# A change to a kernel

A Trainium2 kernel in Tile. Each change is traced through the code before it is run; then its result is given, and at the end why.

## The reference

~~~python
import numpy as np
def setup_inputs():
    B, S, D = 8, 8192, 512
    return {
        "x": np.random.randn(B, S, D).astype(np.float32),
        "lengths": np.random.randint(16, S, size=(B,)).astype(np.int64),
        "w": np.random.randn(D, D).astype(np.float32),
    }
def reference(x, lengths, w):
    B, S, D = x.shape
    pos = np.arange(S)[None, :, None]
    mask = (pos < lengths[:, None, None]).astype(np.float32)
    masked = x * mask
    cs = np.cumsum(masked, axis=1)
    midpoints = (lengths // 2).clip(0)
    b_idx = np.arange(B)
    mid_features = cs[b_idx, midpoints, :]
    return np.matmul(mid_features[:, None, :], w).squeeze(1).astype(np.float32)
import numpy as _np_drawn
_drawn = setup_inputs
def setup_inputs():
    _np_drawn.random.seed(118111574)
    return _drawn()
~~~

## The kernel

This version passes the check below.

~~~python
from contextlib import ExitStack
import concourse.bass as bass
import concourse.tile as tile
from concourse import mybir
from concourse._compat import with_exitstack
F32 = mybir.dt.float32
I32 = mybir.dt.int32
ALU = mybir.AluOpType
AX = mybir.AxisListType
P = 128
@with_exitstack
def kernel_body(
    ctx: ExitStack,
    tc: tile.TileContext,
    x: bass.AP,
    lengths: bass.AP,
    w: bass.AP,
    out: bass.AP,
):
    nc = tc.nc
    ctx.enter_context(nc.allow_non_contiguous_dma(reason="lengths"))
    ctx.enter_context(nc.allow_low_precision(reason="whole numbers below 2**24"))
    B, S, D = x.shape
    U = 8
    KC = D // P
    R = 3
    UB = S // U
    TOP, HEAD = 64, 256
    PARTS = 2
    FB = B // PARTS
    FU, BU = FB * (HEAD - TOP) // P, FB * TOP // P
    HU = HEAD // U
    C = -(-B * (S // 2 // U + 1 - HU) // P)
    FAR = 1 << 17
    IDLE = 2
    xu = x.rearrange("b (q u) d -> (b q) (u d)", u=U)
    lens_words = lengths.tensor.reshape([B]).bitcast(I32).ap().rearrange("(o t) -> o t", o=1)
    ctx.enter_context(tc.tile_critical(no_gpsimd_drain=True))
    def sb(name, shape, dt=F32):
        return ctx.enter_context(nc.sbuf_tensor(name, shape, dt))
    def ps(name, shape):
        return ctx.enter_context(nc.psum_tensor(name, shape, F32))
    def sem(name):
        return tc.alloc_semaphore(name)
    xt = sb("xt", [P, R, U * D])
    wt = sb("wt", [P, KC, D])
    lens = sb("lens", [1, 2 * B], I32)
    xb = sb("xb", [P, PARTS, BU * D])
    none = sb("none", [1, B])
    l16 = sb("l16", [1, B], I32)
    l2 = sb("l2", [1, B], I32)
    mm_ = sb("mm_", [1, B])
    row = sb("row", [1, 2 * (B + 1)])
    row2 = sb("row2", [1, 2 * B])
    up_i = sb("up_i", [1, 1], I32)
    count = sb("count", [1, 1], I32)
    zero = sb("zero", [1, D], mybir.dt.bfloat16)
    ones = sb("ones", [1, P])
    p4 = sb("p4", [P, 1], I32)
    at_i = sb("at_i", [P, C], I32)
    v_i = sb("v_i", [P, C * U], I32)
    r_i = sb("r_i", [P, FU + BU, FB], I32)
    h_f = sb("h_f", [P, FB], I32)
    off = sb("off", [P, FB])
    r_f = sb("r_f", [P, FU + BU, FB])
    v_f = sb("v_f", [P, C * U])
    z = sb("z", [P, C, B + 2])
    ge = sb("ge", [P, C, B + 1])
    idx = sb("idx", [P, C], I32)
    early = sb("early", [P, C, U, B])
    wc = sb("wc", [P, C, U * B])
    ww = sb("ww", [P, (R * U + PARTS * BU) * B])
    now = sb("now", [P, R], I32)
    told_i = sb("told_i", [1, 1], I32)
    fold_i = sb("fold_i", [P, B], I32)
    fold_m = sb("fold_m", [P, B], I32)
    fold = sb("fold", [P, B])
    s_sb = sb("s_sb", [P, D])
    mf_sb = sb("mf_sb", [P, KC, B])
    o_sb = sb("o_sb", [P, D // 2])
    s_ps = ps("s_ps", [P, D])
    mf_ps = ps("mf_ps", [P, KC * B])
    o_ps = ps("o_ps", [P, P])
    bc_ps = ps("bc_ps", [P, D])
    b2_ps = ps("b2_ps", [P, D])
    idle_ps = ps("idle_ps", [P, D])
    s_full = [sem(f"full{k}") for k in range(R)]
    s_back = [sem(f"back{k}") for k in range(PARTS)]
    s_w = [sem(f"w{k}") for k in range(3)]
    s_front = [sem(f"front{k}") for k in range(PARTS)]
    s_len, s_out, s_pool, s_dve, s_pe, s_done, s_wr, s_rdy, s_act, s_now, s_two, s_zero = (
        sem(n) for n in ("len", "out", "pool", "dve", "pe", "done", "wr", "rdy", "act", "now", "two", "zero"))
    END = "gather_end"
    HALVES = [slice(0, D // 2), slice(D // 2, D)]
    QUARTERS = [slice(0, D // 2, 2), slice(1, D // 2, 2), slice(2 * P, 3 * P), slice(3 * P, D)]
    W_AT = (0, 2, 3)
    def weights_of(s):
        return ww[:, s * U * B:(s + 1) * U * B]
    def weights_by_rows(at, n):
        return ww[:, at * B:(at + n) * B].rearrange("p (u b) -> p u b", b=B)
    def ring(eng, name, left, body):
        for s in range(R):
            with nc.body(f"{name}_0_{s}", valid_engines=[eng.engine]):
                eng.br_cmp(left, s, f"{name}_1_{s}", f"{name}_end", "IS_GT")
            with nc.body(f"{name}_1_{s}", valid_engines=[eng.engine]):
                body(s)
                if s == R - 1:
                    eng.reg_sub(left, left, R)
                eng.br(f"{name}_0_{(s + 1) % R}")
    def sync(sp):
        left = sp.alloc_register("left_sp")
        full = sp.alloc_register("full_sp")
        have = sp.alloc_register("have_sp")
        sp.reg_mov(full, 16)
        sp.reg_mov(have, 1)
        sp.wait_ge(s_dve, marks["front"])
        sp.load(left, count[:])
        sp.wait_ge(s_zero, 1)
        for f in range(PARTS):
            sp.wait_ge(s_front[f], 16)
            sp.sem_inc(s_rdy, 1)
        sp.br("sy_0_0")
        def relay(s):
            sp.wait_ge(s_wr, have)
            sp.wait_ge(s_full[s], full)
            sp.sem_inc(s_rdy, 1)
            sp.reg_add(have, have, 1)
            if s == R - 1:
                sp.reg_add(full, full, 16)
        ring(sp, "sy", left, relay)
        with nc.body("sy_end", valid_engines=[sp.engine]):
            sp.wait_ge(s_dve, marks["out"])
            store(sp, 0)
            sp.br(END)
    def scalar(act):
        act.memzero(xt[:, 1:, FU * D:]).then_inc(s_zero, 1)
        left = act.alloc_register("left_act")
        turn = act.alloc_register("turn_act")
        act.load(left, count[:])._wait_ge(s_dve, marks["count"])
        act.reg_sub(left, left, R)
        act.reg_mov(turn, R)
        act.wait_ge(s_dve, marks["w0"])
        for s in range(R):
            if s > 0:
                act.wait_ge(s_done, s)
            act.copy(out=weights_of(s), in_=wc[:, s]).then_inc(s_wr, 1)
        act.wait_ge(s_dve, marks["table"])
        act.br("ac_0_0")
        def weigh(s):
            act.wait_ge(s_done, turn)
            c = act.snap(turn)
            act.copy(out=now[:, s:s + 1], in_=idx[:, bass.ds(c, 1)]).then_inc(s_now, 1)
            act.wait_ge(s_dve, marks["w"])
            act.copy(out=weights_of(s), in_=wc[:, bass.ds(c, 1)].rearrange("p c e -> p (c e)"),
                     ).then_inc(s_wr, 1)
            act.reg_add(turn, turn, 1)
        ring(act, "ac", left, weigh)
        with nc.body("ac_end", valid_engines=[act.engine]):
            act.wait_ge(s_pe, 3)
            act.copy(out=s_sb[64:], in_=s_ps[64:]).then_inc(s_act, 1)
            act.wait_ge(s_pe, 5)
            for j in range(2):
                act.copy(out=o_sb[64:64 + B, j * P:(j + 1) * P],
                         in_=o_ps[64 + 32 * j:64 + 32 * j + B, :P]).then_inc(s_act, 1)
            act.wait_ge(s_act, 3)
            store(act, 1)
            act.br(END)
    def store(eng, g):
        eng.dma_start(out=out[:, HALVES[g]], in_=o_sb[64 * g:64 * g + B]).then_inc(s_out, 16)
    def gpsimd(pool):
        pool.iota(v_i[:], pattern=[[P * U, C], [1, U]], base=HEAD, channel_multiplier=0)
        pool.iota(r_i[:, FU:], pattern=[[2, BU], [-(BU // 2), FB]], base=0,
                  channel_multiplier=BU // 2).then_inc(s_pool, 1)
        pool.wait_ge(s_pool, 1)
        for k in range(4):
            pool.iota(at_i[32 * k:32 * k + 32], pattern=[[P, C]],
                      base=64 * (k % 2) + 8 * (k // 2) + 63 * 8 * k,
                      channel_multiplier=16).then_inc(s_pool, 1)
        pool.wait_ge(s_pool, 5)
        pool.iota(r_i[:, :FU], pattern=[[2, FU], [-(FU // 2), FB]], base=2 * TOP,
                  channel_multiplier=FU // 2)
        pool.iota(fold_i[:], pattern=[[-1, B]], base=P, channel_multiplier=1).then_inc(s_pool, 1)
        def fetch(to, units, at, n, full):
            pool.indirect_dma_start(
                out=to, out_offset=None, in_=units,
                in_offset=bass.IndirectOffsetOnAxis(ap=at, axis=0),
                bounds_check=n - 1, oob_is_err=False).then_inc(full, 16)
        left = pool.alloc_register("left_pool")
        pool.wait_ge(s_dve, marks["count"])
        pool.load(left, count[:])
        pool.wait_ge(s_dve, marks["idx"])
        pool.br("gp_b_0")
        for c in range(R):
            if c > 0:
                with nc.body(f"gp_a_{c}", valid_engines=[pool.engine]):
                    pool.br_cmp(left, c, f"gp_b_{c}", "gp_end", "IS_GT")
            with nc.body(f"gp_b_{c}", valid_engines=[pool.engine]):
                if c > 0:
                    pool.wait_ge(s_done, c)
                fetch(xt[:, c], xu, now[:, c:c + 1], B * UB, s_full[c])
                if c == R - 1:
                    pool.iota(told_i[:], pattern=[[0, 1]], base=0, channel_multiplier=0,
                              ).then_inc(s_two, 1)
                    pool.reg_sub(left, left, R)
                pool.br(f"gp_a_{c + 1}" if c + 1 < R else "gp_0_0")
        def gather(s):
            pool.sem_inc(s_now, -1)._wait_ge(s_now, 1)
            fetch(xt[:, s], xu, now[:, s:s + 1], B * UB, s_full[s])
        ring(pool, "gp", left, gather)
        with nc.body("gp_end", valid_engines=[pool.engine]):
            pool.sem_inc(s_two, 1)
            for f in range(PARTS):
                pool.dma_start(out=xb[:, f], in_=x[FB * f:FB * (f + 1), :TOP].rearrange(
                    "b (q u) d -> q b (u d)", u=BU)).then_inc(s_back[f], 16)
            pool.dma_start(out=wt[:, :2], in_=w[HALVES[0]].rearrange("(p k) d -> p k d", k=2),
                           ).then_inc(s_w[0], 16)
            for k in (2, 3):
                pool.dma_start(out=wt[:, k], in_=w[QUARTERS[k]]).then_inc(s_w[k - 1], 16)
            pool.drain()
            pool.wait_ge(s_out, 32)
            pool.br(END)
    marks = {}
    done = [0]
    def vector(dve):
        def step(do, *args, wait=True, **kw):
            if done[0] and wait:
                dve.wait_ge(s_dve, done[0])
            do(*args, **kw).then_inc(s_dve, 1)
            done[0] += 1
        def fill(t, value):
            step(dve.memset, t, float(value), wait=False)
        def mark(name):
            marks[name] = done[0]
        tt = dve.tensor_tensor
        ts = dve.tensor_scalar
        stt = dve.scalar_tensor_tensor
        fill(ones[:], 1)
        fill(zero[:], 0)
        fill(none[:], 0)
        fill(row[:, :1], 0)
        fill(row[:, B + 1:B + 2], HU)
        fill(row[:, 2 * B + 1:], FAR)
        mark("ones")
        dve.wait_ge(s_len, 16)
        step(ts, out=l16[:], in0=lens[:, ::2], scalar1=4, scalar2=None,
             op0=ALU.logical_shift_right)
        step(stt, out=mm_[:], in0=l16[:], scalar=float(1 - HU), in1=none[:], op0=ALU.add,
             op1=ALU.max)
        step(dve.tensor_tensor_scan, out=row[:, 1:B + 1], data0=ones[:, :B], data1=mm_[:],
             initial=0.0, op0=ALU.mult, op1=ALU.add)
        step(ts, out=row[:, B + 2:2 * B + 1], in0=mm_[:, :B - 1], scalar1=-1.0, scalar2=float(UB),
             op0=ALU.mult, op1=ALU.add)
        mark("row")
        dve.wait_ge(s_pool, 1)
        step(ts, out=p4[:], in0=r_i[:, FU, :1], scalar1=2, scalar2=None,
             op0=ALU.logical_shift_right)
        dve.wait_ge(s_pool, 5)
        step(stt, out=z[:, :, 0], in0=p4[:].to_broadcast((P, C)), scalar=-63.0, in1=at_i[:],
             op0=ALU.mult, op1=ALU.add)
        step(ts, out=up_i[:], in0=row[:, B:B + 1], scalar1=1.0, scalar2=float(P - 1), op0=ALU.max,
             op1=ALU.add)
        step(ts, out=count[:], in0=up_i[:], scalar1=7, scalar2=None, op0=ALU.logical_shift_right)
        mark("count")
        dve.wait_ge(s_pe, 1)
        def over(t, a, n):
            return t.unsqueeze(1).to_broadcast((P, a, n))
        starts, jumps = bc_ps[:, :B + 1], bc_ps[:, B + 1:2 * B + 2]
        def table(to, a, e, k):
            n = e - a
            step(tt, out=ge[:, a:e], in0=z[:, a:e, :1].to_broadcast((P, n, B + 1)),
                 in1=over(starts, n, B + 1), op=ALU.is_ge)
            step(tt, out=z[:, a:e, 1:], in0=ge[:, a:e], in1=over(jumps, n, B + 1), op=ALU.mult)
            step(dve.tensor_reduce, out=to, in_=z[:, a:e, :k], axis=AX.X, op=ALU.add)
        table(now[:], 0, R, B + 1)
        mark("idx")
        step(ts, out=l2[:], in0=lens[:, ::2], scalar1=1, scalar2=None, op0=ALU.logical_shift_right)
        step(stt, out=row2[:, :B], in0=l2[:], scalar=1.0, in1=lens[:, ::2], op0=ALU.add,
             op1=ALU.min)
        step(stt, out=row2[:, B:2 * B], in0=row[:, :B], scalar=float(U), in1=row2[:, :B],
             op0=ALU.mult, op1=ALU.add)
        mark("row2")
        fill(ww[:], 0)
        dve.wait_ge(s_pool, 6)
        step(ts, out=h_f[:], in0=r_i[:, FU], scalar1=FB - 1, scalar2=None, op0=ALU.bitwise_and)
        step(ts, out=off[:], in0=h_f[:], scalar1=0, scalar2=float(FAR), op0=ALU.not_equal,
             op1=ALU.mult)
        step(stt, out=r_f[:], in0=r_i[:], scalar=0.5, in1=over(off[:], FU + BU, FB),
             op0=ALU.mult, op1=ALU.add)
        dve.wait_ge(s_pe, 2)
        rows, ends = b2_ps[:, :B], b2_ps[:, B:2 * B]
        def static(at, n, f, u):
            mine = slice(FB * f, FB * (f + 1))
            step(tt, out=weights_by_rows(at, n)[:, :, mine], in0=r_f[:, u:u + n],
                 in1=over(rows[:, mine], n, FB), op=ALU.is_lt, wait=(at == U))
        for f in range(PARTS):
            static((f + 1) * U, FU, f, 0)
        for f in range(PARTS):
            static(R * U + f * BU, BU, f, FU)
        mark("front")
        step(stt, out=v_f[:], in0=z[:, 0, :1].to_broadcast((P, C * U)), scalar=float(U),
             in1=v_i[:], op0=ALU.mult, op1=ALU.add)
        def weights(a, e):
            n = e - a
            step(tt, out=early[:, a:e].rearrange("p c u b -> p (c u) b"),
                 in0=v_f[:, a * U:e * U].unsqueeze(2).to_broadcast((P, n * U, B)),
                 in1=over(ends, n * U, B), op=ALU.is_lt)
            step(tt, out=wc[:, a:e].rearrange("p c (u b) -> p c u b", b=B), in0=early[:, a:e],
                 in1=ge[:, a:e, :B].unsqueeze(2).to_broadcast((P, n, U, B)), op=ALU.mult)
        weights(0, R)
        mark("w0")
        table(idx[:, R:], R, C, B + 2)
        mark("table")
        step(ts, out=fold_m[:], in0=fold_i[:], scalar1=31, scalar2=None, op0=ALU.bitwise_and)
        step(ts, out=fold[:], in0=fold_m[:], scalar1=0, scalar2=None, op0=ALU.is_equal)
        dve.wait_ge(s_two, 1)
        weights(R, C)
        mark("w")
        dve.wait_ge(s_pe, 3)
        step(dve.tensor_copy, out=s_sb[:64], in_=s_ps[:64])
        mark("s")
        dve.wait_ge(s_pe, 4)
        step(dve.tensor_copy, out=mf_sb[:].rearrange("p k m -> p (k m)"), in_=mf_ps[:])
        mark("mf")
        dve.wait_ge(s_pe, 5)
        for j in range(2):
            step(dve.tensor_copy, out=o_sb[:B, j * P:(j + 1) * P], in_=o_ps[32 * j:32 * j + B, :P],
                 wait=False)
        mark("out")
        dve.br(END)
    def tensor(pe):
        def add(to, j, weights, rows):
            return pe.matmul(to[32 * j:32 * j + weights.shape[1], :rows.shape[1]], lhsT=weights,
                             rhs=rows, start=False, stop=False, skip_group_check=True,
                             tile_position=(0, 32 * j))
        def clear(to, width):
            pe.matmul(to[:, :width], lhsT=zero[:, :P], rhs=zero[:, :width], start=True, stop=False,
                      skip_group_check=True)
        def idle():
            for _ in range(IDLE):
                pe.matmul(idle_ps[:FB], lhsT=r_f[:, 0, :], rhs=ge[:, 0, :1].to_broadcast((P, D)),
                          start=True, stop=True, skip_group_check=True)
        def slabs(weights, rows, n):
            for u in range(n):
                mm = add(s_ps, u % 4, weights[:, u * B:(u + 1) * B], rows[:, u * D:(u + 1) * D])
            return mm
        with nc.body("pe_0", valid_engines=[pe.engine]):
            pe.wait_ge(s_dve, marks["ones"])
            for name, to, of in (("row", bc_ps, row), ("row2", b2_ps, row2)):
                pe.wait_ge(s_dve, marks[name])
                pe.matmul(to[:, :of.shape[1]], lhsT=ones[:], rhs=of[:], start=True, stop=True,
                          ).then_inc(s_pe, 1)
                if name == "row":
                    for at, width in ((s_ps, D), (mf_ps, KC * B)):
                        clear(at, width)
            pe.load(left, count[:])
            pe.reg_add(left, left, R)
            pe.br("pe_3_1")
        for s in range(R):
            with nc.body(f"pe_0_{s}", valid_engines=[pe.engine]):
                pe.br_cmp(left, s + 1, f"pe_1_{s}", f"pe_2_{s}", "IS_GT")
            with nc.body(f"pe_1_{s}", valid_engines=[pe.engine]):
                idle()
                pe.br(f"pe_2_{s}")
            with nc.body(f"pe_2_{s}", valid_engines=[pe.engine]):
                pe.br_cmp(left, s, f"pe_3_{s}", "pe_end", "IS_GT")
            with nc.body(f"pe_3_{s}", valid_engines=[pe.engine]):
                pe.sem_inc(s_rdy, -1)._wait_ge(s_rdy, 1)
                slabs(weights_of(s), xt[:, s], U).then_inc(s_done, 1)
                if s == R - 1:
                    pe.reg_sub(left, left, R)
                pe.br(f"pe_0_{(s + 1) % R}")
        with nc.body("pe_end", valid_engines=[pe.engine]):
            for f in range(PARTS):
                pe.wait_ge(s_back[f], 16)
                at = (R * U + f * BU) * B
                mm = slabs(ww[:, at:at + BU * B], xb[:, f], BU)
            mm.then_inc(s_pe, 1)
            for k, at in enumerate(QUARTERS):
                if k == 0:
                    pe.wait_ge(s_dve, marks["s"])
                    pe.wait_ge(s_act, 1)
                mm = pe.matmul(mf_ps[:, B * k:B * (k + 1)], lhsT=s_sb[:, at], rhs=fold[:],
                               start=False, stop=(k == KC - 1), skip_group_check=True)
            mm.then_inc(s_pe, 1)
            pe.wait_ge(s_dve, marks["mf"])
            clear(o_ps, P)
            for k in range(KC):
                if k in W_AT:
                    pe.wait_ge(s_w[W_AT.index(k)], 16)
                for j in range(4):
                    mm = add(o_ps, j, mf_sb[:, k], wt[:, k, j * P:(j + 1) * P])
            mm.then_inc(s_pe, 1)
            pe.br(END)
    programs = [(nc.vector, vector, "dv"), (nc.sync, sync, "sy"), (nc.scalar, scalar, "ac"),
                (nc.gpsimd, gpsimd, "gp")]
    for f in range(PARTS):
        nc.sync.dma_start(out=xt[:, f + 1, :FU * D], in_=x[FB * f:FB * (f + 1), TOP:HEAD].rearrange(
            "b (q u) d -> q b (u d)", u=FU)).then_inc(s_front[f], 16)
    nc.scalar.dma_start(out=lens[:], in_=lens_words).then_inc(s_len, 16)
    left = nc.tensor.alloc_register("left_pe")
    nc.tensor.br("pe_0")
    for eng, program, name in programs:
        eng.br(f"{name}_0")
    for eng, program, name in programs:
        with nc.body(f"{name}_0", valid_engines=[eng.engine]):
            program(eng)
    tensor(nc.tensor)
    nc.switch_bb(END)
_INS = ['x', 'lengths', 'w']
_OUTS = [((8, 512), 'float32')]
def kernel(**inputs):
    import numpy as _np
    import concourse.bacc as _bacc
    import concourse.tile as _tile
    from concourse import mybir as _mybir
    from concourse.bass_utils import run_bass_kernel_spmd as _run
    nc = _bacc.Bacc("TRN2", target_bir_lowering=False, num_devices=1)
    arrays, args = {}, []
    for name in _INS:
        a = _np.ascontiguousarray(inputs[name])
        if a.dtype.kind in "iu":
            a = a.astype(_np.int64)
        arrays[f"in_{name}_dram"] = a
        args.append(nc.dram_tensor(f"in_{name}_dram", a.shape, _mybir.dt.from_np(a.dtype), kind="ExternalInput").ap())
    for i, (shape, dtype) in enumerate(_OUTS):
        dt = _mybir.dt.from_np(_np.dtype(dtype))
        args.append(nc.dram_tensor(f"out_{i}_dram", shape, dt, kind="ExternalOutput").ap())
    with _tile.TileContext(nc) as tc:
        kernel_body(tc, *args)
    r = _run(nc, [arrays], core_ids=[0])
    got = tuple(r.results[0][f"out_{i}_dram"] for i in range(len(_OUTS)))
    return got[0]
~~~

## The check

Each version is built for the chip and then run in the instruction-level simulator with its race detector on. The run must end, and the outputs must be finite and agree with the reference within bounds. A version can fail by a data race, a semaphore race, a deadlock, NaN or inf, wrong values, a read of memory that it has not written, or a refusal by the build. The simulator fills memory that was never written with NaN and refuses most reads of bytes that still belong to an earlier tile. Tile gives a tile its slot at its first write; tiles of one tag take their slots in the order in which the code first writes them, while other ready work may be reordered; a deadlock over slots is found when the kernel is built. The race detector takes semaphore waits and drains, with what follows from them, as order. Queue order serves between TensorE's matmuls and transposes, except in the row-tile case below; on another engine it does not order a compute instruction's write after an earlier compute instruction's read, whatever the distance. It also counts as data races, when nothing orders them, two engines on one PSUM bank and 32-partition quadrant, reads included; two matmuls from different row tiles of one tiling mode into one bank and quadrant; and two Pool instructions in which different Q7 cores both read or both write the same 16 partitions, the cores being counted from each operand's start partition. A wait on an engine's compute instruction covers its earlier compute instructions. Most reads of SBUF or PSUM bytes last written under another tensor's name are refused, padding included.

## Change 1, to the kernel above

~~~diff
--- before.py
+++ after.py
@@ -33,6 +33,7 @@
     C = -(-B * (S // 2 // U + 1 - HU) // P)
     FAR = 1 << 17
     IDLE = 2
+    WARM = 2
     xu = x.rearrange("b (q u) d -> (b q) (u d)", u=U)
     lens_words = lengths.tensor.reshape([B]).bitcast(I32).ap().rearrange("(o t) -> o t", o=1)
     ctx.enter_context(tc.tile_critical(no_gpsimd_drain=True))
@@ -54,7 +55,6 @@
     row2 = sb("row2", [1, 2 * B])
     up_i = sb("up_i", [1, 1], I32)
     count = sb("count", [1, 1], I32)
-    zero = sb("zero", [1, D], mybir.dt.bfloat16)
     ones = sb("ones", [1, P])
     p4 = sb("p4", [P, 1], I32)
     at_i = sb("at_i", [P, C], I32)
@@ -72,28 +72,30 @@
     ww = sb("ww", [P, (R * U + PARTS * BU) * B])
     now = sb("now", [P, R], I32)
     told_i = sb("told_i", [1, 1], I32)
-    fold_i = sb("fold_i", [P, B], I32)
-    fold_m = sb("fold_m", [P, B], I32)
+    fold_i = sb("fold_i", [P, 2, B], I32)
+    fold_m = sb("fold_m", [P, 2, B], I32)
+    fold2 = sb("fold2", [P, 2, B])
     fold = sb("fold", [P, B])
     s_sb = sb("s_sb", [P, D])
+    d_sb = sb("d_sb", [P, D // 2])
     mf_sb = sb("mf_sb", [P, KC, B])
     o_sb = sb("o_sb", [P, D // 2])
     s_ps = ps("s_ps", [P, D])
-    mf_ps = ps("mf_ps", [P, KC * B])
+    d_ps = ps("d_ps", [P, D // 2])
+    mf_ps = [ps(f"mf{i}_ps", [P, 2 * B]) for i in range(2)]
     o_ps = ps("o_ps", [P, P])
     bc_ps = ps("bc_ps", [P, D])
     b2_ps = ps("b2_ps", [P, D])
     idle_ps = ps("idle_ps", [P, D])
     s_full = [sem(f"full{k}") for k in range(R)]
     s_back = [sem(f"back{k}") for k in range(PARTS)]
-    s_w = [sem(f"w{k}") for k in range(3)]
+    s_w = [sem(f"w{k}") for k in range(4)]
     s_front = [sem(f"front{k}") for k in range(PARTS)]
     s_len, s_out, s_pool, s_dve, s_pe, s_done, s_wr, s_rdy, s_act, s_now, s_two, s_zero = (
         sem(n) for n in ("len", "out", "pool", "dve", "pe", "done", "wr", "rdy", "act", "now", "two", "zero"))
     END = "gather_end"
     HALVES = [slice(0, D // 2), slice(D // 2, D)]
-    QUARTERS = [slice(0, D // 2, 2), slice(1, D // 2, 2), slice(2 * P, 3 * P), slice(3 * P, D)]
-    W_AT = (0, 2, 3)
+    QUARTERS = [slice(D // 2 * (k // 2) + k % 2, D // 2 * (k // 2 + 1), 2) for k in range(KC)]
     def weights_of(s):
         return ww[:, s * U * B:(s + 1) * U * B]
     def weights_by_rows(at, n):
@@ -115,7 +117,7 @@
         sp.reg_mov(have, 1)
         sp.wait_ge(s_dve, marks["front"])
         sp.load(left, count[:])
-        sp.wait_ge(s_zero, 1)
+        sp.wait_ge(s_zero, 6)
         for f in range(PARTS):
             sp.wait_ge(s_front[f], 16)
             sp.sem_inc(s_rdy, 1)
@@ -129,11 +131,14 @@
                 sp.reg_add(full, full, 16)
         ring(sp, "sy", left, relay)
         with nc.body("sy_end", valid_engines=[sp.engine]):
-            sp.wait_ge(s_dve, marks["out"])
+            sp.wait_ge(s_dve, marks["out0"])
+            sp.wait_ge(s_act, 3)
             store(sp, 0)
             sp.br(END)
     def scalar(act):
         act.memzero(xt[:, 1:, FU * D:]).then_inc(s_zero, 1)
+        for bank in (s_ps, d_ps, *mf_ps, o_ps):
+            act.memzero(bank[:]).then_inc(s_zero, 1)
         left = act.alloc_register("left_act")
         turn = act.alloc_register("turn_act")
         act.load(left, count[:])._wait_ge(s_dve, marks["count"])
@@ -156,13 +161,15 @@
             act.reg_add(turn, turn, 1)
         ring(act, "ac", left, weigh)
         with nc.body("ac_end", valid_engines=[act.engine]):
-            act.wait_ge(s_pe, 3)
-            act.copy(out=s_sb[64:], in_=s_ps[64:]).then_inc(s_act, 1)
-            act.wait_ge(s_pe, 5)
-            for j in range(2):
-                act.copy(out=o_sb[64:64 + B, j * P:(j + 1) * P],
-                         in_=o_ps[64 + 32 * j:64 + 32 * j + B, :P]).then_inc(s_act, 1)
-            act.wait_ge(s_act, 3)
+            act.wait_ge(s_pe, 4)
+            for at in (slice(0, P), slice(P, 2 * P)):
+                act.copy(out=d_sb[:, at], in_=d_ps[:, at]).then_inc(s_act, 1)
+            for g in range(2):
+                act.wait_ge(s_pe, 7 + g)
+                act.copy(out=o_sb[64 * g:64 * g + B, P:], in_=o_ps[64 * g + 32:64 * g + 32 + B, :P],
+                         ).then_inc(s_act, 1)
+            act.wait_ge(s_act, 4)
+            act.wait_ge(s_dve, marks["out1"])
             store(act, 1)
             act.br(END)
     def store(eng, g):
@@ -179,15 +186,14 @@
         pool.wait_ge(s_pool, 5)
         pool.iota(r_i[:, :FU], pattern=[[2, FU], [-(FU // 2), FB]], base=2 * TOP,
                   channel_multiplier=FU // 2)
-        pool.iota(fold_i[:], pattern=[[-1, B]], base=P, channel_multiplier=1).then_inc(s_pool, 1)
+        pool.iota(fold_i[:], pattern=[[-32, 2], [-1, B]], base=P, channel_multiplier=1,
+                  ).then_inc(s_pool, 1)
         def fetch(to, units, at, n, full):
             pool.indirect_dma_start(
                 out=to, out_offset=None, in_=units,
                 in_offset=bass.IndirectOffsetOnAxis(ap=at, axis=0),
                 bounds_check=n - 1, oob_is_err=False).then_inc(full, 16)
         left = pool.alloc_register("left_pool")
-        pool.wait_ge(s_dve, marks["count"])
-        pool.load(left, count[:])
         pool.wait_ge(s_dve, marks["idx"])
         pool.br("gp_b_0")
         for c in range(R):
@@ -198,6 +204,8 @@
                 if c > 0:
                     pool.wait_ge(s_done, c)
                 fetch(xt[:, c], xu, now[:, c:c + 1], B * UB, s_full[c])
+                if c == 0:
+                    pool.load(left, count[:])
                 if c == R - 1:
                     pool.iota(told_i[:], pattern=[[0, 1]], base=0, channel_multiplier=0,
                               ).then_inc(s_two, 1)
@@ -214,8 +222,9 @@
                     "b (q u) d -> q b (u d)", u=BU)).then_inc(s_back[f], 16)
             pool.dma_start(out=wt[:, :2], in_=w[HALVES[0]].rearrange("(p k) d -> p k d", k=2),
                            ).then_inc(s_w[0], 16)
-            for k in (2, 3):
-                pool.dma_start(out=wt[:, k], in_=w[QUARTERS[k]]).then_inc(s_w[k - 1], 16)
+            pool.dma_start(out=wt[:, 2], in_=w[QUARTERS[2]]).then_inc(s_w[1], 16)
+            for g, at in enumerate(HALVES):
+                pool.dma_start(out=wt[:, 3, at], in_=w[QUARTERS[3], at]).then_inc(s_w[2 + g], 16)
             pool.drain()
             pool.wait_ge(s_out, 32)
             pool.br(END)
@@ -235,7 +244,6 @@
         ts = dve.tensor_scalar
         stt = dve.scalar_tensor_tensor
         fill(ones[:], 1)
-        fill(zero[:], 0)
         fill(none[:], 0)
         fill(row[:, :1], 0)
         fill(row[:, B + 1:B + 2], HU)
@@ -310,86 +318,98 @@
         mark("w0")
         table(idx[:, R:], R, C, B + 2)
         mark("table")
-        step(ts, out=fold_m[:], in0=fold_i[:], scalar1=31, scalar2=None, op0=ALU.bitwise_and)
-        step(ts, out=fold[:], in0=fold_m[:], scalar1=0, scalar2=None, op0=ALU.is_equal)
+        step(ts, out=fold_m[:], in0=fold_i[:], scalar1=63, scalar2=None, op0=ALU.bitwise_and)
+        step(ts, out=fold2[:], in0=fold_m[:], scalar1=0, scalar2=None, op0=ALU.is_equal)
+        step(tt, out=fold[:], in0=fold2[:, 0], in1=fold2[:, 1], op=ALU.add)
         dve.wait_ge(s_two, 1)
         weights(R, C)
         mark("w")
         dve.wait_ge(s_pe, 3)
-        step(dve.tensor_copy, out=s_sb[:64], in_=s_ps[:64])
-        mark("s")
-        dve.wait_ge(s_pe, 4)
-        step(dve.tensor_copy, out=mf_sb[:].rearrange("p k m -> p (k m)"), in_=mf_ps[:])
-        mark("mf")
-        dve.wait_ge(s_pe, 5)
-        for j in range(2):
-            step(dve.tensor_copy, out=o_sb[:B, j * P:(j + 1) * P], in_=o_ps[32 * j:32 * j + B, :P],
+        for i, at in enumerate(HALVES):
+            step(dve.tensor_copy, out=s_sb[:, at], in_=s_ps[:, at], wait=False)
+            mark(f"s{i}")
+        for i in range(2):
+            dve.wait_ge(s_pe, 5 + i)
+            step(dve.tensor_copy, out=mf_sb[:, 2 * i:2 * i + 2].rearrange("p k m -> p (k m)"),
+                 in_=mf_ps[i][:], wait=False)
+            mark(f"mf{i}")
+        for g in range(2):
+            dve.wait_ge(s_pe, 7 + g)
+            step(dve.tensor_copy, out=o_sb[64 * g:64 * g + B, :P], in_=o_ps[64 * g:64 * g + B, :P],
                  wait=False)
-        mark("out")
+            mark(f"out{g}")
         dve.br(END)
     def tensor(pe):
         def add(to, j, weights, rows):
             return pe.matmul(to[32 * j:32 * j + weights.shape[1], :rows.shape[1]], lhsT=weights,
                              rhs=rows, start=False, stop=False, skip_group_check=True,
                              tile_position=(0, 32 * j))
-        def clear(to, width):
-            pe.matmul(to[:, :width], lhsT=zero[:, :P], rhs=zero[:, :width], start=True, stop=False,
-                      skip_group_check=True)
-        def idle():
-            for _ in range(IDLE):
-                pe.matmul(idle_ps[:FB], lhsT=r_f[:, 0, :], rhs=ge[:, 0, :1].to_broadcast((P, D)),
+        def idle(n):
+            for _ in range(n):
+                pe.matmul(idle_ps[:FB], lhsT=ge[:, 0, :FB], rhs=ge[:, 0, :1].to_broadcast((P, D)),
                           start=True, stop=True, skip_group_check=True)
-        def slabs(weights, rows, n):
-            for u in range(n):
-                mm = add(s_ps, u % 4, weights[:, u * B:(u + 1) * B], rows[:, u * D:(u + 1) * D])
-            return mm
+        turn = pe.alloc_register("turn_pe")
         with nc.body("pe_0", valid_engines=[pe.engine]):
-            pe.wait_ge(s_dve, marks["ones"])
-            for name, to, of in (("row", bc_ps, row), ("row2", b2_ps, row2)):
+            for name, to, of, n in (("row", bc_ps, row, 1), ("row2", b2_ps, row2, WARM)):
                 pe.wait_ge(s_dve, marks[name])
                 pe.matmul(to[:, :of.shape[1]], lhsT=ones[:], rhs=of[:], start=True, stop=True,
                           ).then_inc(s_pe, 1)
-                if name == "row":
-                    for at, width in ((s_ps, D), (mf_ps, KC * B)):
-                        clear(at, width)
+                pe.wait_ge(s_dve, marks["idx"])
+                idle(n)
             pe.load(left, count[:])
-            pe.reg_add(left, left, R)
+            pe.reg_add(left, left, PARTS)
             pe.br("pe_3_1")
         for s in range(R):
-            with nc.body(f"pe_0_{s}", valid_engines=[pe.engine]):
-                pe.br_cmp(left, s + 1, f"pe_1_{s}", f"pe_2_{s}", "IS_GT")
-            with nc.body(f"pe_1_{s}", valid_engines=[pe.engine]):
-                idle()
-                pe.br(f"pe_2_{s}")
-            with nc.body(f"pe_2_{s}", valid_engines=[pe.engine]):
-                pe.br_cmp(left, s, f"pe_3_{s}", "pe_end", "IS_GT")
             with nc.body(f"pe_3_{s}", valid_engines=[pe.engine]):
                 pe.sem_inc(s_rdy, -1)._wait_ge(s_rdy, 1)
-                slabs(weights_of(s), xt[:, s], U).then_inc(s_done, 1)
-                if s == R - 1:
-                    pe.reg_sub(left, left, R)
-                pe.br(f"pe_0_{(s + 1) % R}")
+                for u in range(U):
+                    mm = add(s_ps, u % 4, weights_of(s)[:, u * B:(u + 1) * B],
+                             xt[:, s, u * D:(u + 1) * D])
+                mm.then_inc(s_done, 1)
+                pe.reg_mov(turn, (s + 1) % R)
+                pe.br("pe_next")
+        with nc.body("pe_next", valid_engines=[pe.engine]):
+            pe.reg_sub(left, left, 1)
+            pe.br_cmp(left, 0, "pe_more", "pe_end", "IS_GT")
+        with nc.body("pe_more", valid_engines=[pe.engine]):
+            pe.br_cmp(left, 1, "pe_idle", "pe_to", "IS_GT")
+        with nc.body("pe_idle", valid_engines=[pe.engine]):
+            idle(IDLE)
+            pe.br("pe_to")
+        with nc.body("pe_to", valid_engines=[pe.engine]):
+            pe.br_cmp(turn, 0, "pe_to2", "pe_3_0", "IS_GT")
+        with nc.body("pe_to2", valid_engines=[pe.engine]):
+            pe.br_cmp(turn, 1, "pe_3_2", "pe_3_1", "IS_GT")
         with nc.body("pe_end", valid_engines=[pe.engine]):
             for f in range(PARTS):
                 pe.wait_ge(s_back[f], 16)
-                at = (R * U + f * BU) * B
-                mm = slabs(ww[:, at:at + BU * B], xb[:, f], BU)
+                for u in range(BU):
+                    at = (R * U + f * BU + u) * B
+                    for h in range(2):
+                        mm = add(d_ps, 2 * u + h, ww[:, at:at + B],
+                                 xb[:, f, u * D + h:(u + 1) * D:2])
+                        if f == 0 and u == 0 and h == 0:
+                            mm.then_inc(s_pe, 1)
             mm.then_inc(s_pe, 1)
-            for k, at in enumerate(QUARTERS):
-                if k == 0:
-                    pe.wait_ge(s_dve, marks["s"])
-                    pe.wait_ge(s_act, 1)
-                mm = pe.matmul(mf_ps[:, B * k:B * (k + 1)], lhsT=s_sb[:, at], rhs=fold[:],
-                               start=False, stop=(k == KC - 1), skip_group_check=True)
-            mm.then_inc(s_pe, 1)
-            pe.wait_ge(s_dve, marks["mf"])
-            clear(o_ps, P)
+            for i in range(2):
+                pe.wait_ge(s_dve, marks[f"s{i}"])
+                for k in (2 * i, 2 * i + 1):
+                    pe.matmul(mf_ps[i][:, B * (k % 2):B * (k % 2 + 1)], lhsT=s_sb[:, QUARTERS[k]], rhs=fold[:],
+                              start=False, stop=False, skip_group_check=True)
+                pe.wait_ge(s_act, i + 1)
+                pe.matmul(mf_ps[i][:], lhsT=d_sb[:, i * P:(i + 1) * P],
+                          rhs=fold2[:].rearrange("p h b -> p (h b)"), start=False, stop=True,
+                          skip_group_check=True).then_inc(s_pe, 1)
             for k in range(KC):
-                if k in W_AT:
-                    pe.wait_ge(s_w[W_AT.index(k)], 16)
+                if k % 2 == 0:
+                    pe.wait_ge(s_dve, marks[f"mf{k // 2}"])
+                    pe.wait_ge(s_w[k // 2], 16)
                 for j in range(4):
+                    if k == KC - 1 and j % 2 == 0:
+                        pe.wait_ge(s_w[2 + j // 2], 16)
                     mm = add(o_ps, j, mf_sb[:, k], wt[:, k, j * P:(j + 1) * P])
-            mm.then_inc(s_pe, 1)
+                    if k == KC - 1 and j % 2 == 1:
+                        mm.then_inc(s_pe, 1)
             pe.br(END)
     programs = [(nc.vector, vector, "dv"), (nc.sync, sync, "sy"), (nc.scalar, scalar, "ac"),
                 (nc.gpsimd, gpsimd, "gp")]
~~~

### Trace

**Step 1. Hunks, in order.**
- `WARM = 2` is added. The SBUF buffer `zero` goes.
- `fold_i` and `fold_m` become `[P, 2, B]`. `fold2` and `d_sb` are new.
- PSUM gains `d_ps` `[P, 256]`, and `mf_ps` becomes two tensors `[P, 16]`.
- `s_w` grows to four semaphores. `QUARTERS` is all stride 2 and `W_AT` goes.
- SP waits `s_zero` 6. Its store waits `out0` and `s_act` 3.
- ACT zeroes five PSUM tensors, and its tail is rewritten.
- Pool has a new fold iota, moves its `count` load, and splits the last weight DMA.
- DVE has a new fold and a new tail.
- PE loses `clear` and `slabs`. Idle operands change, the ring becomes `pe_next`/`pe_more`/`pe_to` with a `turn` register, and the tail is rewritten.

**Step 2. Do the PSUM tensors fit, and in separate banks?** They are s, d, mf0, mf1, o, bc, b2 and idle: eight tensors, none above 2 KiB, against eight banks. Dense packing in the old list would put `idle_ps` at bytes 6784 to 8832, across a bank line, under a 512-column matmul. So that list cannot have been packed purely end to end. The language text speaks of disjoint bank ranges for live tensors. Eight banks are exactly filled. The allocator itself is not printed, which leaves a small residue of doubt.

**Step 3. Who initialises the accumulators now that no matmul has `start=True` there?** `for bank in (s_ps, d_ps, *mf_ps, o_ps): act.memzero(bank[:]).then_inc(s_zero, 1)` makes five increments after the `xt` one, so six in all. SP runs `sp.wait_ge(s_zero, 6)` before its first `sp.sem_inc(s_rdy, 1)`, and PE takes `s_rdy` before its first slab. All later accumulating matmuls follow on PE. The Trainium skill's PSUM page says that zero is the one seed safe in either bit state on trn2: add onto zero, or overwrite. ScalarE may write fp32 to PSUM. Rows 8 to 31 of each quadrant hold zero, so full-height reads find written data. Earlier PE matmuls touch only bc, b2 and idle. Ordered and finite.

**Step 4. Does anything still use `zero`, or wait on `ones`?** `clear` was the only reader of `zero`, and it is gone. PE now waits `marks["row"]`, which is above the fill of `ones` on the same count, so `ones` is covered.

**Step 5. Idle operands.** `lhsT=ge[:, 0, :FB]` is `[128, 4]`, with an fp32 rhs of 512 columns. `table(now[:], 0, R, B + 1)` writes `ge[:, 0:3]` before mark `idx`, and PE waits `marks["idx"]` before each idle of `pe_0`. Could DVE rewrite it later? The second table writes `ge[:, R:C]` only, and `weights` only reads. Could the wait form a cycle? DVE needs `s_pe` 1 for `idx`, and the row matmul gives it before PE's wait. `row2` needs no further PE signal. No cycle.

**Step 6. The PE ring.** `left = count + 2`, starting at `pe_3_1`.
- With count 1: slot 1 runs and turn is 2. Left becomes 2, so idle, then `pe_to`, `pe_to2`, and `pe_3_2`.
- Turn is then 0 and left 1. There is no idle, and `pe_3_0` runs. Left becomes 0 and control goes to `pe_end`. Three slabs.
- With count 5: the slots are 1, 2, 0, 1, 2, 0, 1, seven slabs.

The old loop started at `count + 3` but compared with the slot number: slots 1 and 2, then subtract 3, then count more. That gives the same `count + 2`. SP gives `s_rdy` twice plus once per chunk, the same number. `s_done` still rises once a slab, so `pool.wait_ge(s_done, c)` keeps its meaning. Each label used has a body, and the removed `pe_0_s`, `pe_1_s` and `pe_2_s` have no remaining caller.

**Step 7. Pool's moved load.** `pool.load(left, count[:])` follows the first fetch. The preceding wait on `idx` is later than `count`, and the first compare of `left` is in `gp_a_1`. Closed.

**Step 8. Fold values.** `fold_i = 128 + p - 32h - b`, masked by 63. For h = 0 the ones are at p = b and b + 64, and for h = 1 at b + 32 and b + 96. `fold`, their sum, has ones at p mod 32 = b. DVE waits `s_pool` 6 earlier, which is the fold iota's increment. The minimum is 89, so nothing is negative.

**Step 9. The back slabs.** BU = 2. `add(d_ps, 2 * u + h, ...)` puts parity h on quadrants 0 and 2, or 1 and 3, which is exactly `fold2[:, h]`. `xb[:, f, u * D + h:(u + 1) * D:2]` has 256 columns for either h. Column i·128 + m of parity h is feature 2(128i + m) + h. `QUARTERS[2i + h]` starts at 256i + h with step 2, the same feature. In `mf_ps[i]` column block h takes both. Weights agree: `(p k) d` gives rows 2p + k, and chunks 2 and 3 give rows 256 + 2m and 257 + 2m. The values line up.

**Step 10. `s_pe` and the handoffs.** The counts are: row 1, row2 2, first d matmul 3, last d matmul 4, mf0 5, mf1 6, k = 3 j = 1 gives 7, j = 3 gives 8. The first and last d matmuls differ, so no instruction gets two increments.
- DVE reads `s_ps` at 3. PE completes matmuls in order and writes `s_ps` no more.
- ACT reads `d_ps` at 4, after the last d write, while PE can only write mf banks.
- PE waits `s0`/`s1`, then `s_act` 1 or 2, matching the two `d_sb` copies.
- DVE reads mf0 at 5 while PE writes mf1: different tensors and banks.

**Step 11. Early read of `o_ps` at 7: a collision?** At that point PE may still write k = 3, j = 2 and 3, quadrants 2 and 3. DVE reads rows 0 to 7 and ACT rows 32 to 39, quadrants 0 and 1. The PSUM page says that different quadrants of one bank may be accessed together. At 8 DVE reads 64 and ACT reads 96, and PE has finished. All matmuls are one row tile. No conflict.

**Step 12. Weights and stores.** k = 0 waits `s_w[0]`, k = 2 waits `s_w[1]`, k = 3 j = 0 waits `s_w[2]`, and j = 2 waits `s_w[3]`. The halves cover j 0–1 and 2–3. Row group 64g of `o_sb` holds j = 2g from DVE and j = 2g + 1 from ACT. Store 0 waits `out0` and `s_act` 3, and store 1 waits `s_act` 4 and `out1`. ACT's four increments are the two d copies and the two output copies. Complete.

**Step 13. Deadlock in the tail.** PE's back wait needs Pool's `gp_end`, which needs only gathers and semaphore increments. DVE, ACT and PE then alternate without a backward wait.

**Step 14. Weighing.** No place led to a fault. The riskiest access is the reading of `o_ps` during PE's last matmuls, closed by `if k == KC - 1 and j % 2 == 1: mm.then_inc(s_pe, 1)` together with the quadrant split. The loss of `start=True` is closed by `sp.wait_ge(s_zero, 6)`. The residue is the exact filling of eight banks. The forecast is a pass.

Verdict before the run: it passes the check (chance of passing: 83 in 100).

### Result

The version passed the check. It also gave the right result on a Trainium2 chip.

## Why change 1 passed

A near version failed with a data race:

~~~text
PsumBankConflict: PSUM bank conflict (core 0): DVE READ(mf_ps) and the earlier PE WRITE(mf_ps) both use PSUM bank 2, partitions 0-31, and nothing orders them: the earlier instruction is PE instruction #165 and engine DVE is only synchronized with PE instructions through #162.
Prior Instruction I-372 :  PE Matmult wait:S[act]>=2 out=[dt.float32@mf_ps_set+16:[[32, 128], [1, 16]]] in=[dt.float32@fold2_set:[[16, 128], [1, 16]], dt.float32@d_sb_set+128:[[256, 128], [1, 128]]] start_tensor_calc=False stop_tensor_calc=True tile_size=(128, 128) tile_position=(0, 0)  update:S[pe]++1
[cut]
~~~

From that version to this one:

~~~diff
--- before.py
+++ after.py
@@ -83,5 +83,5 @@
     s_ps = ps("s_ps", [P, D])
     d_ps = ps("d_ps", [P, D // 2])
-    mf_ps = ps("mf_ps", [P, KC * B])
+    mf_ps = [ps(f"mf{i}_ps", [P, 2 * B]) for i in range(2)]
     o_ps = ps("o_ps", [P, P])
     bc_ps = ps("bc_ps", [P, D])
@@ -118,5 +118,5 @@
         sp.wait_ge(s_dve, marks["front"])
         sp.load(left, count[:])
-        sp.wait_ge(s_zero, 5)
+        sp.wait_ge(s_zero, 6)
         for f in range(PARTS):
             sp.wait_ge(s_front[f], 16)
@@ -138,5 +138,5 @@
     def scalar(act):
         act.memzero(xt[:, 1:, FU * D:]).then_inc(s_zero, 1)
-        for bank in (s_ps, d_ps, mf_ps, o_ps):
+        for bank in (s_ps, d_ps, *mf_ps, o_ps):
             act.memzero(bank[:]).then_inc(s_zero, 1)
         left = act.alloc_register("left_act")
@@ -329,8 +329,8 @@
             step(dve.tensor_copy, out=s_sb[:, at], in_=s_ps[:, at], wait=False)
             mark(f"s{i}")
-        for i, at in enumerate((slice(0, 2 * B), slice(2 * B, 4 * B))):
+        for i in range(2):
             dve.wait_ge(s_pe, 5 + i)
             step(dve.tensor_copy, out=mf_sb[:, 2 * i:2 * i + 2].rearrange("p k m -> p (k m)"),
-                 in_=mf_ps[:, at], wait=False)
+                 in_=mf_ps[i][:], wait=False)
             mark(f"mf{i}")
         for g in range(2):
@@ -395,9 +395,9 @@
                 pe.wait_ge(s_dve, marks[f"s{i}"])
                 for k in (2 * i, 2 * i + 1):
-                    pe.matmul(mf_ps[:, B * k:B * (k + 1)], lhsT=s_sb[:, QUARTERS[k]], rhs=fold[:],
+                    pe.matmul(mf_ps[i][:, B * (k % 2):B * (k % 2 + 1)], lhsT=s_sb[:, QUARTERS[k]], rhs=fold[:],
                               start=False, stop=False, skip_group_check=True)
                 pe.wait_ge(s_act, i + 1)
-                pe.matmul(mf_ps[:, 2 * B * i:2 * B * (i + 1)], lhsT=d_sb[:, i * P:(i + 1) * P],
-                          rhs=fold2[:].rearrange("p h b -> p (h b)"), start=False, stop=(i == 1),
+                pe.matmul(mf_ps[i][:], lhsT=d_sb[:, i * P:(i + 1) * P],
+                          rhs=fold2[:].rearrange("p h b -> p (h b)"), start=False, stop=True,
                           skip_group_check=True).then_inc(s_pe, 1)
             for k in range(KC):
~~~

It most easily breaks at the overlap in the tail. DVE copies the first half of `mf` after `dve.wait_ge(s_pe, 5 + i)` with i = 0, while PE may already be running the three matmuls of the second half. What keeps this right is `mf_ps = [ps(f"mf{i}_ps", [P, 2 * B]) for i in range(2)]`, with `in_=mf_ps[i][:]` on DVE and `mf_ps[i]` as the matmul output on PE.

The near version held both halves in one `mf_ps`. Its message names PE #165, a write at `mf_ps_set+16` (columns 16 to 31, the second half) that updates `S[pe]`, against a DVE read in bank 2, partitions 0-31. DVE was synchronized only through #162. That is likely the matmul which raises `s_pe` to 5, since three matmuls follow for i = 1. The DVE read is likely the first copy, of columns 0 to 15.

Disjoint columns did not help. The deciding rule, from the check's text and the PSUM page, is that two engines on one bank and one 32-partition quadrant conflict whatever the address. Under Tile, PSUM tensors that are live together get disjoint bank ranges; for these tensors the placement code is not printed, but the pass agrees with separate banks.

The trace in hindsight. The forecast was right. Step 10 decided it: DVE reads mf0 at 5 while PE writes mf1, "different tensors and banks", which is the pair of the near version's message. Recounted and holding: eight PSUM tensors, six `s_zero` increments, `count + 2` slabs, fold minimum 89, `s_pe` up to 8.

Step 14 ranked the `o_ps` read first; that read is safe by quadrant, and the near run broke at `mf_ps` instead. Step 2 rested on the unprinted allocator. The pass settles for the simulator that the eight tensors fit and that the halves do not collide; the right result on a chip agrees.

To carry over. When a change lets one engine evacuate part of a PSUM result while TensorE still writes another part, check that the two parts differ in bank or in 32-partition quadrant; disjoint columns of one bank are not enough.
